# A change to a kernel

A Trainium2 kernel in Tile. Each change is traced through the code before it is run; then its result is given, and at the end why.

## The inputs

From the reference program:

~~~python
D_MODEL = 1024
BATCH = 1
SEQ = 2048
DEPTH = 1
CHUNK = 64
POOL_WIDTH = 1024
POOL_WINDOWS = (2, 4, 8, 16)
POOL_GROUPS = len(POOL_WINDOWS)
POOL_GROUP_WIDTH = POOL_WIDTH // POOL_GROUPS
HGRN_WIDTH = 1024
HGRN_EXPAND = 128
HGRN_HEADS = HGRN_WIDTH // HGRN_EXPAND
HGRN_HEAD_V = HGRN_WIDTH // HGRN_HEADS
MIX_WIDTH = POOL_WIDTH + HGRN_WIDTH
IN_WIDTH = 2 * POOL_WIDTH + 4 * HGRN_WIDTH
EPS = 1e-6
kernel_name = "hybrid_pool_hgrn2_adaln_block"
_drawn_inputs = setup_inputs
def setup_inputs(seed: int = 0) -> dict:
    key = jax.random.key(seed)
    ks = jax.random.split(key, 12)
    f32 = jnp.float32
    x = jax.random.normal(ks[0], (BATCH, SEQ, D_MODEL), f32)
    c = jax.random.normal(ks[1], (BATCH, D_MODEL), f32)
    norm_pre_w = 1.0 + 0.05 * jax.random.normal(ks[2], (DEPTH, D_MODEL), f32)
    ada_w = 0.5 * D_MODEL ** -0.5 * jax.random.normal(ks[3], (DEPTH, D_MODEL, 3 * D_MODEL), f32)
    ada_b = 0.01 * jax.random.normal(ks[4], (DEPTH, 3 * D_MODEL), f32)
    w_in = D_MODEL ** -0.5 * jax.random.normal(ks[5], (DEPTH, D_MODEL, IN_WIDTH), f32)
    pool_w = POOL_GROUP_WIDTH ** -0.5 * jax.random.normal(
        ks[6], (DEPTH, POOL_GROUPS, POOL_GROUP_WIDTH, POOL_GROUP_WIDTH), f32)
    pool_scale = 1.0 + 0.05 * jax.random.normal(ks[7], (DEPTH, POOL_WIDTH), f32)
    hgrn_lower_bounds = 0.5 * jax.random.normal(ks[8], (DEPTH, HGRN_WIDTH), f32)
    hgrn_norm_w = 1.0 + 0.05 * jax.random.normal(ks[9], (DEPTH, HGRN_HEAD_V), f32)
    w_out = MIX_WIDTH ** -0.5 * jax.random.normal(ks[10], (DEPTH, MIX_WIDTH, D_MODEL), f32)
    norm_post_w = 1.0 + 0.05 * jax.random.normal(ks[11], (DEPTH, D_MODEL), f32)
    return {"x": x, "c": c, "norm_pre_w": norm_pre_w, "ada_w": ada_w, "ada_b": ada_b,
            "w_in": w_in, "pool_w": pool_w, "pool_scale": pool_scale,
            "hgrn_lower_bounds": hgrn_lower_bounds, "hgrn_norm_w": hgrn_norm_w,
            "w_out": w_out, "norm_post_w": norm_post_w}
def setup_inputs(seed=0):
    import zlib
    import numpy as np
    out = dict(_drawn_inputs(seed))
    spreads = {}
    factors = {'ada_b': 4.513, 'pool_scale': 5.579, 'hgrn_norm_w': 4.362, 'norm_post_w': 3.601}
    for name, (base, spread) in spreads.items():
        noise = np.random.default_rng([zlib.crc32(name.encode()), seed]).standard_normal(out[name].shape)
        drawn = base * np.exp(spread * noise) if base else spread * noise
        out[name] = __import__('jax').numpy.asarray(drawn.astype(out[name].dtype))
    for name, factor in factors.items():
        out[name] = (out[name] * factor).astype(out[name].dtype)
    return out
~~~

## The kernel

This version passes the check below.

~~~python
from contextlib import nullcontext
import numpy as np
import concourse.bacc as bacc
import concourse.bass as bass
from concourse import mybir
from concourse.bass_utils import run_bass_kernel_spmd
from concourse.masks import make_identity
from concourse.tile import TileContext
F32 = mybir.dt.float32
F32R = mybir.dt.float32r
BF16 = mybir.dt.bfloat16
U8 = mybir.dt.uint8
AF = mybir.ActivationFunctionType
ALU = mybir.AluOpType
PSUM = bass.MemoryType.PSUM
DRAM = bass.MemoryType.DRAM
P = 128
D = 1024
KB = D // P
KH = KB // 2
T = 2048
DEPTH = 1
HALF = 1024
BLK = 512
C = 128
NC_ = BLK // C
HEADS = 8
WINDOWS = (2, 4, 8, 16)
GW = 256
EPS = 1e-6
U0, G0, Q0, F0, V0, H0 = 0, 1024, 2048, 3072, 4096, 5120
MB = 16
L_ = 16
def view(ap, offset, dims):
    return bass.AP(tensor=ap.tensor, offset=ap.offset + offset, ap=[ap.ap[0]] + [list(d) for d in dims])
def build(nc, tc, a):
    w_in = a["w_in"][0].rearrange("(k p) n -> p k n", p=P)
    w_out = a["w_out"][0].rearrange("(k p) n -> p k n", p=P)
    ada_w = a["ada_w"][0].rearrange("(p j) n -> p j n", j=KB)
    x = a["x"][0]
    out = a["out"][0]
    with tc.tile_pool(name="dram", bufs=1, space=DRAM) as dram, \
            tc.tile_pool(name="const", bufs=1) as cp, \
            tc.tile_pool(name="big", bufs=1) as big, \
            tc.tile_pool(name="psum", bufs=1, space=PSUM) as pp:
        wup = dram.tile([D, D], F32, name="wup")
        mix = dram.tile([T // P, P, MB, P], F32, name="mix")
        hsd = dram.tile([8, P, KH, BLK], F32, name="hsd")
        gnrow = dram.tile([1, D], F32, name="gnrow")
        wos = [dram.tile([4, P, KH, BLK], F32, name=f"wos{i}") for i in range(2)]
        ypart = dram.tile([T // P, P, D], F32, name="ypart")
        wsd = [dram.tile([7, P, 2, BLK], F32, name=f"wsd{i}") for i in range(3 * KB)]
        def s_tile(name, shape=(P, 2, BLK), dt=F32R):
            return big.tile(list(shape), dt, name=name, tag="s", bufs=28)
        def w_tile(name):
            return big.tile([P, 2, BLK], F32R, name=name, tag="w", bufs=6)
        def raw_tile(name, shape, dt=F32):
            return big.tile(shape, dt, name=name, tag="raw", bufs=1)
        def bank(tag, shape=(P, BLK)):
            bufs = {"mm": 3, "lv": 2, "o": 1, "kv": 1, "tp": 1}[tag]
            return pp.tile(list(shape), F32, name="ps_" + tag, tag="ps_" + tag, bufs=bufs)
        ident = cp.tile([P, P], F32, name="ident")
        make_identity(nc, ident)
        ones = cp.tile([P, P], F32, name="ones")
        nc.vector.memset(ones, 1.0)
        mhalf = cp.tile([P, 4], F32, name="mhalf")
        nc.vector.memset(mhalf, -0.5)
        rc = cp.tile([P, 4, 16], F32, name="rc")
        for g, w in enumerate(WINDOWS):
            for t in range(w - 1):
                nc.gpsimd.memset(rc[:, g, t:t + 1], float(np.float32(w) / np.float32(t + 1)))
        accs = []
        for i in range(2):
            t_ = cp.tile([P, NC_, C], F32, name=f"attn{i}")
            d_ = cp.tile([P, NC_, 32], F32, name=f"diag{i}")
            nc.gpsimd.memset(t_, 0.0)
            nc.gpsimd.memset(d_, 0.0)
            accs.append((t_, d_))
        state = [cp.tile([P, P], F32, name=f"state{h}") for h in range(HEADS)]
        halo = cp.tile([P, KB, L_], F32, name="halo")
        nc.gpsimd.memset(halo, 0.0)
        vec = cp.tile([P, 64], F32, name="vec")
        af = cp.tile([P, KB], F32, name="af")
        lb = cp.tile([P, KB], F32, name="lb")
        omlb = cp.tile([P, KB], F32, name="omlb")
        nomlb = cp.tile([P, KB], F32, name="nomlb")
        def rstd_of(ss, n, inv):
            nc.gpsimd.tensor_scalar(ss, ss, inv, EPS, ALU.mult, ALU.add)
            nc.gpsimd.tensor_tensor(ss, ss, mhalf[:, 0:n], ALU.pow)
        loads = []
        def load(dst, src):
            with tc.issue_after(loads[-1]) if loads else nullcontext():
                loads.append(nc.sync.dma_start(dst, src).ins)
        def modulate(eng, dst, src, k):
            if eng is nc.scalar:
                return nc.scalar.activation(dst, src, AF.Identity, scale=af[:, k:k + 1], bias=sh[:, k:k + 1])
            else:
                eng.tensor_scalar(dst, src, af[:, k:k + 1], sh[:, k:k + 1], ALU.mult, ALU.add)
        def part(hi, lo, raw):
            nc.scalar.copy(hi, raw)
            nc.vector.tensor_tensor(lo, raw, hi.bitcast(F32), ALU.subtract)
        wsp_cm = tc.tile_pool(name="wsp", bufs=1)
        wsp = wsp_cm.__enter__()
        ws_cm = tc.tile_pool(name="ws", bufs=1)
        ws = ws_cm.__enter__()
        def short(name, tag, bufs=1, n=BLK, pool=None):
            return (pool or wsp).tile([P, n], F32, name=name, tag=tag, bufs=bufs)
        masks = {0: cp.tile([P, 32], U8, name="mask0"), 1: cp.tile([P, 16], U8, name="mask1")}
        for q in range(4):
            qs = slice(q * 32, (q + 1) * 32)
            nc.vector.tensor_copy(masks[0][qs], ident[qs, qs])
            nc.vector.tensor_copy(masks[1][qs], ident[qs, qs].rearrange("p (n two) -> p n two", two=2)[:, :, 0])
        mt = wsp.tile([P, 64], F32, name="mt", tag="hx", bufs=2)
        for m in (2, 4, 8, 16):
            n = 64 // m
            mv = mt.rearrange("p (n m) -> p n m", m=m)
            nc.gpsimd.memset(mt, 1.0)
            nc.gpsimd.affine_select(out=mv, in_=mv, compare_op=ALU.is_ge, fill=0.0, base=0,
                                    pattern=[[-2 * m, n], [0, m]], channel_multiplier=1)
            nc.gpsimd.affine_select(out=mv, in_=mv, compare_op=ALU.is_ge, fill=0.0, base=m - 1,
                                    pattern=[[2 * m, n], [0, m]], channel_multiplier=-1)
            masks[m] = cp.tile([P, 16], U8, name=f"mask{m}")
            for q in range(4):
                qs = slice(q * 32, (q + 1) * 32)
                nc.vector.tensor_copy(masks[m][qs], mt[qs, q * 16:(q + 1) * 16])
        wup_v = wup.rearrange("(k p) n -> p k n", p=P)
        names = ("A11", "S1", "S2", "A12", "S3", "S4", "A22")
        S = {}
        stage = {(b, h): [s_tile("xn", dt=F32) for _ in range(2)] for b in range(2) for h in range(2)}
        stage[1, 1][1] = ws.tile([P, 2, BLK], F32, name="xn", tag="qk", bufs=4)
        def operand(raws):
            r = []
            for raw in raws:
                hi, lo = s_tile("hi"), s_tile("lo")
                for k in range(2):
                    part(hi[:, k], lo[:, k], raw[:, k])
                    r.append((hi[:, k], lo[:, k]))
            return r
        def fold_pool(g):
            raws = [s_tile("uraw", (P, 4, GW), F32) for _ in range(2)]
            for k4 in range(2):
                load(raws[k4], w_in[:, k4 * 4:k4 * 4 + 4, U0 + g * GW:U0 + (g + 1) * GW])
            pw = ws.tile([P, 2, GW], F32, name="pw", tag="f", bufs=2)
            load(pw, a["pool_w"][0, g].rearrange("(b p) n -> p b n", p=P))
            wo = [s_tile("wo", (P, 4, GW), F32) for _ in range(2)]
            for k4 in range(2):
                wuT = wsp.tile([P, 2, BLK], F32, name="wuT", tag="x1", bufs=1) if g >= 2 else \
                    big.tile([P, 2, BLK], F32, name="wuT", tag="w", bufs=6)
                for b in range(2):
                    ps = bank("lv")
                    for k in range(4):
                        nc.tensor.transpose(ps[:, k * P:(k + 1) * P], raws[k4][:, k, b * P:(b + 1) * P], ident)
                    nc.scalar.copy(wuT[:, b], ps)
                for k2 in range(0, 4, 2):
                    ps = bank("mm", (P, 2, GW))
                    for k in range(2):
                        for b in range(2):
                            nc.tensor.matmul(ps[:, k], wuT[:, b, (k2 + k) * P:(k2 + k + 1) * P], pw[:, b],
                                             start=b == 0, stop=b == 1)
                    nc.scalar.copy(wo[k4][:, k2:k2 + 2], ps)
            def store():
                for k4 in range(2):
                    nc.sync.dma_start(wup_v[:, k4 * 4:k4 * 4 + 4, g * GW:(g + 1) * GW], wo[k4])
            return store
        ct = cp.tile([P, KB], F32, name="ct")
        load(ct, a["c"][0].rearrange("(p j) -> p j", j=KB))
        rows = wsp.tile([P, P], F32, name="rows", tag="w0", bufs=2)
        nc.vector.memset(rows, 0.0)
        nc.scalar.dma_start(rows[0:8], a["norm_pre_w"][0].rearrange("(k p) -> k p", p=P))
        nc.scalar.dma_start(rows[8:32], a["ada_b"][0].rearrange("(k p) -> k p", p=P))
        nc.scalar.dma_start(rows[32:40], a["hgrn_lower_bounds"][0].rearrange("(k p) -> k p", p=P))
        nc.scalar.dma_start(rows[40:48], a["pool_scale"][0].rearrange("(k p) -> k p", p=P))
        nc.scalar.dma_start(rows[48:49], a["hgrn_norm_w"])
        b0 = cp.tile([P, KB], F32, name="b0")
        mx = cp.tile([P, KB], F32, name="mx")
        sm = cp.tile([P, KB], F32, name="sm")
        vps = bank("tp", (P, P))
        nc.tensor.transpose(vps, rows, ident)
        nc.vector.tensor_copy(vec, vps[:, 0:64])
        nc.vector.tensor_copy(b0, vec[:, 32:40])
        nc.vector.tensor_copy(mx, b0)
        nc.vector.tensor_tensor(b0, b0, mx, ALU.subtract)
        nc.scalar.activation(b0, b0, AF.Exp)
        nc.vector.tensor_copy(sm, b0)
        nc.vector.reciprocal(sm, sm)
        nc.vector.tensor_tensor(sm, b0, sm, ALU.mult)
        nc.vector.tensor_tensor(lb, sm, sm, ALU.subtract)
        nc.vector.tensor_scalar(omlb, lb, -1.0, 1.0, ALU.mult, ALU.add)
        nc.vector.tensor_scalar(nomlb, lb, 1.0, -1.0, ALU.mult, ALU.add)
        sc = cp.tile([P, KB], F32, name="sc")
        nc.scalar.activation(sc, ct, AF.Sigmoid)
        nc.vector.tensor_tensor(sc, sc, ct, ALU.mult)
        acc = [ws.tile([P, D], F32, name="acc", tag="qk", bufs=4) for _ in range(2)]
        def ada_part(half, j0):
            for j in range(j0, j0 + 2):
                t_ = s_tile("ada", (P, D), F32)
                load(t_, ada_w[:, j, half * D:(half + 1) * D])
                with tc.high_priority():
                    if j == 0:
                        nc.vector.tensor_scalar(acc[half], t_, sc[:, 0:1], None, ALU.mult)
                    else:
                        nc.vector.scalar_tensor_tensor(acc[half], t_, sc[:, j:j + 1], acc[half], ALU.mult, ALU.add)
        def first_x(s):
            xt = [s_tile("xt", (P, D), F32) for _ in range(2)]
            for i in range(2):
                load(xt[i], x[s * 256 + i * P:s * 256 + (i + 1) * P])
            with tc.high_priority():
                ss = wsp.tile([P, 2], F32, name="ss", tag="ss", bufs=4)
                for i in range(2):
                    junk = wsp.tile([P, D], BF16, name="junk", tag="junk", bufs=1)
                    nc.scalar.activation(junk, xt[i], AF.Square, accum_out=ss[:, i:i + 1])
                rstd_of(ss, 2, 1.0 / D)
                for i in range(2):
                    nc.vector.tensor_scalar(xt[i], xt[i], ss[:, i:i + 1], None, ALU.mult)
                for k in range(0, KB, 2):
                    ps = bank("kv" if k % 4 else "tp", (P, 2, 2 * P))
                    for kk in range(2):
                        for i in range(2):
                            nc.tensor.transpose(ps[:, kk, i * P:(i + 1) * P], xt[i][:, (k + kk) * P:(k + kk + 1) * P], ident)
                    nc.scalar.copy(stage[s // 2, k // KH][k % KH // 2][:, :, s % 2 * 256:(s % 2 + 1) * 256], ps)
        folded = [fold_pool(0), fold_pool(1)]
        for j in range(0, KB, 2):
            ada_part(1, j)
        for s in range(4):
            first_x(s)
        for j in range(0, KB, 2):
            ada_part(0, j)
        mod = bank("o", (P, 2, KB))
        sh = cp.tile([P, KB], F32, name="sh")
        with tc.high_priority():
            for half in (1, 0):
                for k in range(KB):
                    nc.tensor.matmul(mod[:, half, k:k + 1], acc[half][:, k * P:(k + 1) * P], ones[:, 0:1],
                                     start=True, stop=True)
                if half:
                    nc.vector.tensor_tensor(af, mod[:, 1], vec[:, 16:24], ALU.add)
                    nc.vector.scalar_tensor_tensor(af, af, 1.0, vec[:, 0:8], ALU.add, ALU.mult)
                else:
                    shifted = nc.vector.tensor_tensor(sh, mod[:, 0], vec[:, 8:16], ALU.add).ins
        def granule(no, parts, ld=nc.sync.dma_start, begin=None):
            raw = raw_tile("wraw", [P, KB, 2 * P])
            for i, (src, c0) in enumerate(parts):
                ld(raw[:, :, i * P:(i + 1) * P], src[:, :, c0:c0 + P])
            B11, B12 = raw[:, 0:KH, 0:P], raw[:, 0:KH, P:]
            B21, B22 = raw[:, KH:, 0:P], raw[:, KH:, P:]
            def put(src, i):
                w = w_tile("w")
                wv = w.rearrange("p s (k n) -> p s k n", n=P)
                part(wv[:, 0], wv[:, 1], src)
                if begin:
                    folded.append(lambda: nc.sync.dma_start(wsd[no][i], w.bitcast(F32)))
                else:
                    nc.sync.dma_start(wsd[no][i], w.bitcast(F32))
                return wv
            r = {}
            r[0] = put(B11, 0)
            if begin:
                r[3] = put(B21, 3)
            nc.gpsimd.tensor_tensor(B11, B12, B11, ALU.subtract)
            with tc.issue_after(shifted) if begin else nullcontext():
                r[1] = put(B11, 1)
            nc.gpsimd.tensor_tensor(B12, B22, B12, ALU.subtract)
            nc.gpsimd.tensor_tensor(B11, B22, B11, ALU.subtract)
            r[2] = put(B11, 2)
            if not begin:
                r[3] = put(B21, 3)
            r[4] = put(B12, 4)
            r[5] = put(B22, 5)
            nc.gpsimd.tensor_tensor(B21, B21, B11, ALU.subtract)
            with tc.issue_after(begin) if begin else nullcontext():
                r[6] = put(B21, 6)
            return r
        def granule_again(no):
            pair = raw_tile("wpair", [P, 2, 2, BLK], F32R)
            nc.sync.dma_start(pair.bitcast(F32), wsd[no][0:2].rearrange("o p s n -> p o s n"))
            r = [pair[:, 0], pair[:, 1]]
            for i in range(2, 7):
                w = w_tile("w")
                nc.sync.dma_start(w.bitcast(F32), wsd[no][i])
                r.append(w)
            return [w.rearrange("p s (k n) -> p s k n", n=P) for w in r]
        side = []
        pace = [0.0, 1.0]
        def beside(groups, delay=0):
            side.extend([lambda: None] * delay + groups)
            pace[:] = [0.0, (len(side) + 1) / 27]
        def tick():
            pace[0] += pace[1]
            while pace[0] >= 1 and side:
                pace[0] -= 1
                side.pop(0)()
        def drain():
            while side:
                side.pop(0)()
        def product(ps, w, s, start):
            for k in range(KH):
                tick()
                for a_, b_ in ((0, 0), (0, 1), (1, 0)):
                    nc.tensor.matmul(ps, w[:, a_, k], s[k][b_], start=start and k == a_ == b_ == 0,
                                     stop=k == KH - 1 and a_ == 1, skip_group_check=not start)
        def quad(W, c12, c21, c22, begin=None, out=False):
            X, Z, Y = bank("mm"), bank("mm"), bank("mm")
            product(X, W[0], S["A11"], True)
            with tc.high_priority():
                nc.scalar.copy(c21, X)
            if begin:
                product(X, W[3], S["A12"], False)
                begin()
            product(Z, W[1], S["S1"], True)
            with tc.high_priority():
                if out:
                    nc.vector.tensor_tensor(c22, Z, c21, ALU.add)
                else:
                    nc.scalar.copy(c22, Z)
                    nc.gpsimd.tensor_tensor(c22, c22, c21, ALU.add)
            product(Y, W[2], S["S2"], True)
            with tc.high_priority():
                nc.vector.tensor_tensor(c12, Y, c21, ALU.add)
            if not begin:
                product(X, W[3], S["A12"], False)
            product(Y, W[4], S["S3"], False)
            with tc.high_priority():
                nc.vector.tensor_tensor(c22, Y, c22, ALU.add)
            product(Z, W[5], S["S4"], False)
            with tc.high_priority():
                nc.vector.tensor_tensor(c12, Z, c12, ALU.add)
            product(Y, W[6], S["A22"], False)
            with tc.high_priority():
                nc.vector.tensor_tensor(c21, Y, c21, ALU.add)
            return X
        def first_block():
            for n in ("A11", "A12"):
                S[n] = []
                for j in range(2):
                    hi, lo = s_tile("hi"), s_tile("lo")
                    for k in range(2):
                        kb = (n == "A12") * KH + 2 * j + k
                        t_ = stage[0, kb // KH][j][:, k]
                        last = modulate(nc.scalar, hi[:, k], t_, kb)
                        modulate(nc.gpsimd if k else nc.vector, t_, t_, kb)
                        nc.vector.tensor_tensor(lo[:, k], t_, hi[:, k].bitcast(F32), ALU.subtract)
                        S[n].append((hi[:, k], lo[:, k]))
            return last.ins
        def first_sums():
            A11, A12, A21, A22 = stage[0, 0], stage[0, 1], stage[1, 0], stage[1, 1]
            S1 = [s_tile("s1", dt=F32) for _ in range(2)]
            for j in range(2):
                for k in range(2):
                    for h, t_ in ((0, A21[j][:, k]), (1, A22[j][:, k])):
                        modulate(nc.scalar if h == 0 else nc.gpsimd if k else nc.vector, t_, t_, h * KH + 2 * j + k)
                    nc.vector.tensor_tensor(S1[j][:, k], A21[j][:, k], A22[j][:, k], ALU.add)
                    nc.gpsimd.tensor_tensor(A21[j][:, k], A11[j][:, k], A21[j][:, k], ALU.subtract)
                    nc.vector.tensor_tensor(A11[j][:, k], S1[j][:, k], A11[j][:, k], ALU.subtract)
            S["S1"] = operand(S1)
            S["S2"] = operand(A11)
            for j in range(2):
                for k in range(2):
                    nc.gpsimd.tensor_tensor(A12[j][:, k], A12[j][:, k], A11[j][:, k], ALU.subtract)
            S["S3"] = operand(A21)
            S["S4"] = operand(A12)
            S["A22"] = operand(A22)
        def second_sums(i):
            n = P // 2
            xt = wsp.tile([P, D], F32, name="x1", tag="x1", bufs=1)
            for b in range(2):
                t = HALF + b * BLK + i * n
                nc.sync.dma_start(xt[b * n:(b + 1) * n], x[t:t + n])
            ss = wsp.tile([P, 1], F32, name="ss1", tag="ss1", bufs=2)
            junk = wsp.tile([P, D], BF16, name="junk", tag="junk", bufs=1)
            def normalise():
                nc.scalar.activation(junk, xt, AF.Square, accum_out=ss)
                rstd_of(ss, 1, 1.0 / D)
                nc.vector.tensor_scalar(xt, xt, ss, None, ALU.mult)
            def group(k4):
                ps = bank("tp", (P, 2, 2, P))
                for k in range(2):
                    for j in range(2):
                        kk = k4 + k + j * KH
                        nc.tensor.transpose(ps[:, k, j], xt[:, kk * P:(kk + 1) * P], ident)
                for k in range(2):
                    hc = short("hc", "hc", n=2 * P).rearrange("p (j t) -> p j t", t=n)
                    hs = short("hs", "hs", n=2 * P).rearrange("p (j t) -> p j t", t=n)
                    for j in range(2):
                        to = hc[:, 2 * j:2 * j + 2].rearrange("p b t -> p (b t)")
                        modulate(nc.scalar, to, ps[:, k, j], k4 + k + j * KH)
                    A11, A21, A12, A22 = (hc[:, j] for j in range(4))
                    S1, S2, S3, S4 = (hs[:, j] for j in range(4))
                    nc.gpsimd.tensor_tensor(S1, A21, A22, ALU.add)
                    nc.gpsimd.tensor_tensor(S2, S1, A11, ALU.subtract)
                    nc.gpsimd.tensor_tensor(S3, A11, A21, ALU.subtract)
                    nc.gpsimd.tensor_tensor(S4, A12, S2, ALU.subtract)
                    for j, t_ in ((0, hc), (4, hs)):
                        nc.sync.dma_start(hsd[j:j + 4, :, k4 + k, i * n:(i + 1) * n].rearrange("j p t -> p j t"), t_)
            return [normalise, lambda: None, lambda: group(0), lambda: None, lambda: group(2)]
        def load_sums():
            of = {"A11": 0, "A12": 2, "A22": 3, "S1": 4, "S2": 5, "S3": 6, "S4": 7}
            for n in names:
                raws = [s_tile("sum", dt=F32), ws.tile([P, 2, BLK], F32, name="sum", tag="qk", bufs=4) if n == names[-1] else s_tile("sum", dt=F32)]
                for j, raw in enumerate(raws):
                    nc.sync.dma_start(raw, hsd[of[n], :, 2 * j:2 * j + 2])
                S[n] = operand(raws)
        def gate_row():
            gn = wsp.tile([P, D], F32, name="gn", tag="x1", bufs=1)
            got = []
            def fetch(j, n):
                t_ = short("adag", "junk")
                nc.sync.dma_start(t_, ada_w[:, j, 2 * D + n * BLK:2 * D + (n + 1) * BLK])
                got.append(t_)
            def add(j, n):
                ns = slice(n * BLK, (n + 1) * BLK)
                t_ = got.pop(0)
                if j == 0:
                    nc.vector.tensor_scalar(gn[:, ns], t_, sc[:, 0:1], None, ALU.mult)
                else:
                    nc.vector.scalar_tensor_tensor(gn[:, ns], t_, sc[:, j:j + 1], gn[:, ns], ALU.mult, ALU.add)
                n = 2 * j + n + 1
                if n < 2 * KB:
                    fetch(n // 2, n % 2)
            def total(n):
                ns = slice(n * 2 * P, (n + 1) * 2 * P)
                b_, w_ = (short("rowb", tag, n=2 * P)[0:1] for tag in ("hc", "hs"))
                nc.sync.dma_start(b_, a["ada_b"][:, 2 * D + n * 2 * P:2 * D + (n + 1) * 2 * P])
                nc.sync.dma_start(w_, a["norm_post_w"][:, ns])
                ps = bank("lv", (P, 2 * P))
                nc.tensor.matmul(ps, ones, gn[:, ns], start=True, stop=True)
                nc.vector.tensor_tensor(b_, ps[0:1], b_, ALU.add)
                nc.vector.tensor_tensor(b_, b_, w_, ALU.mult)
                nc.sync.dma_start(gnrow[:, ns], b_)
            fetch(0, 0)
            return [lambda i=i: add(i // 2, i % 2) for i in range(2 * KB)] + [lambda i=i: total(i) for i in range(4)]
        def store_mix(kb, t0, src):
            j = t0 // P
            nc.sync.dma_start(mix[j:j + NC_, :, kb].rearrange("j p t -> p j t"), src.rearrange("p (j t) -> p j t", t=P))
        def pool_block(kb, t0, ue, last_ue, gate, pre):
            g = kb // 2
            win = WINDOWS[g]
            L = win - 1
            sg = short("sg", "og", 3)
            with tc.high_priority():
                nc.scalar.activation(sg, gate, AF.Sigmoid)
                nc.vector.tensor_tensor(sg, gate, sg, ALU.mult)
            nc.gpsimd.tensor_copy(ue[:, 0:L_], last_ue)
            s_ = short("s_", "w0", 2, n=L_ + BLK)
            nc.vector.tensor_tensor(s_[:, 2:], ue[:, 2:], ue[:, 1:-1], ALU.add)
            d = 2
            while d < win:
                s2 = short("s2", "wh", n=L_ + BLK)
                lo_ = 2 * d
                nc.vector.tensor_tensor(s2[:, lo_:], s_[:, lo_:], s_[:, lo_ - d:-d], ALU.add)
                s_, d = s2, 2 * d
                if d < win:
                    s3 = short("s3", "w0", 2, n=L_ + BLK)
                    lo_ = 2 * d
                    nc.vector.tensor_tensor(s3[:, lo_:], s_[:, lo_:], s_[:, lo_ - d:-d], ALU.add)
                    s_, d = s3, 2 * d
            if t0 == 0:
                nc.vector.tensor_tensor(s_[:, L_:L_ + L], s_[:, L_:L_ + L], rc[:, g, 0:L], ALU.mult)
            dd = s_[:, L_:]
            nc.vector.scalar_tensor_tensor(dd, dd, 1.0 / win, ue[:, L_:], ALU.mult, ALU.subtract)
            nc.vector.tensor_tensor(sg, sg, dd, ALU.mult)
            store_mix(kb, t0, sg)
        def pool_step(kb, base, W):
            ue = [short("ue", "vc", 2, L_ + BLK) for _ in range(2)]
            gx = short("gx", "hx", 2)
            X = quad(W, ue[0][:, L_:], gx, ue[1][:, L_:])
            pool_block(kb, base, ue[0], halo[:, kb], X, None)
            pool_block(kb, base + BLK, ue[1], ue[0][:, BLK:], gx, None)
            nc.gpsimd.tensor_copy(halo[:, kb], ue[1][:, BLK:])
        def fq_step(hd, W, begin=None):
            qk = [ws.tile([P, 2, BLK], F32, name="qk", tag="qk", bufs=4) for _ in range(2)]
            fs = [short("f", "f", 2, pool=ws) for _ in range(2)]
            X = quad(W, qk[0][:, 0], fs[1], qk[1][:, 0], begin)
            nc.scalar.activation(fs[0], X, AF.Sigmoid)
            nc.scalar.activation(fs[1], fs[1], AF.Sigmoid)
            r = []
            for b in range(2):
                f, Q, K = fs[b], qk[b][:, 0], qk[b][:, 1]
                nc.scalar.activation(K, f, AF.Identity, scale=nomlb[:, hd:hd + 1], bias=omlb[:, hd:hd + 1])
                nc.scalar.activation(f, f, AF.Identity, scale=omlb[:, hd:hd + 1], bias=lb[:, hd:hd + 1])
                tcn = short("tcn", "tcn", 2, pool=ws)
                td = ws.tile([P, NC_], F32, name="td", tag="td", bufs=4)
                tm = {1: f}
                o, src, n = 0, f, BLK
                while n > NC_:
                    sv = src.rearrange("p (n two) -> p n two", two=2)
                    n //= 2
                    dst = tcn[:, o:o + n] if n > NC_ else td
                    nc.gpsimd.tensor_tensor(dst, sv[:, :, 0], sv[:, :, 1], ALU.mult)
                    tm[BLK // n] = dst
                    src, o = dst, o + n
                r.append((qk[b], tm))
            return r
        def attn_unit(hd, b, qk, tm):
            attn, diag = accs[b]
            Q, K = qk[:, 0], qk[:, 1]
            f = tm[1]
            def sums(w, m):
                n = 32 >> m
                ps = bank("lv", (P, NC_ * n))
                for q in range(4):
                    nc.tensor.matmul(ps[q * 32:(q + 1) * 32], ones[:, 0:32], view(w, q * n, [(4 * n, NC_), (1, n)]),
                                     start=True, stop=True)
                dst = diag if m == 0 else view(diag[:, 0, :], 1, [(32, NC_), (2, n)])
                mk = view(masks[m][:, :], 0, [(0, NC_), (1, n)])
                nc.vector.copy_predicated(dst, mk, ps.rearrange("p (c t) -> p c t", t=n))
            w0 = short("w0", "w0", 2)
            nc.vector.tensor_tensor(w0, Q, K, ALU.mult)
            nc.vector.tensor_tensor(Q, Q, f, ALU.mult)
            odd = []
            def same():
                sums(w0, 0)
                Qp, Kp = (t_.rearrange("p (n two) -> p n two", two=2) for t_ in (Q, K))
                odd.append(short("w1", "w0", 2, n=BLK // 2))
                nc.gpsimd.tensor_tensor(odd[0], Qp[:, :, 1], Kp[:, :, 0], ALU.mult)
            def neighbour():
                sums(odd[0], 1)
                update(1)
            def place(m, data):
                n = 16 // m
                dst = view(diag[:, 0, :], m, [(32, NC_), (2 * m, n), (1, m)])
                mk = view(masks[m][:, :], 0, [(0, NC_), (m, n), (1, m)])
                nc.vector.copy_predicated(dst, mk, view(data, 0, [(16, NC_), (m, n), (1, m)]))
            def update(m):
                n = BLK // (2 * m)
                tv = tm[m]
                if m == 1:
                    dst = view(Q, 1, [(BLK - 1, 2), (2, n)])
                    t_ = view(tv[:, 0:1], 0, [(1, 2), (2, n)])
                else:
                    dst = view(Q, m, [(BLK - m, 2), (2 * m, n), (1, m)])
                    t_ = view(tv[:, 0:1], 0, [(1, 2), (2, n), (0, m)])
                nc.vector.tensor_tensor(dst, dst, t_, ALU.mult)
            def level(m):
                ps = bank("lv", (P, NC_ * 16))
                for c in range(NC_):
                    for q in range(4):
                        t = c * C + q * 32
                        nc.tensor.matmul(ps[q * 32:(q + 1) * 32, c * 16:(c + 1) * 16], K[:, t:t + 32],
                                         view(Q, t + m, [(2 * m, 16 // m), (1, m)]), start=True, stop=True)
                place(m, ps)
                update(m)
                if m == 16:
                    for q in range(4):
                        qs = slice(q * 32, (q + 1) * 32)
                        nc.scalar.copy(attn[qs, :, qs], diag[qs])
            def level32():
                ps = bank("lv", (P, NC_, 32))
                for c in range(NC_):
                    for q in (0, 2):
                        t = c * C + q * 32
                        nc.tensor.matmul(ps[q * 32:(q + 1) * 32, c], K[:, t:t + 32], Q[:, t + 32:t + 64],
                                         start=True, stop=True)
                for q in (0, 2):
                    eng = nc.vector.tensor_copy if q else nc.scalar.copy
                    qs = slice(q * 32, (q + 1) * 32)
                    eng(attn[qs, :, (q + 1) * 32:(q + 2) * 32], ps[qs])
                update(32)
            def level64():
                ps = bank("lv", (P, NC_, 64))
                for c in range(NC_):
                    t = c * C
                    nc.tensor.matmul(ps[0:64, c], K[:, t:t + 64], Q[:, t + 64:t + 128], start=True, stop=True)
                nc.scalar.copy(attn[0:64, :, 64:128], ps[0:64])
                update(64)
            return [same, neighbour, *(lambda m=m: level(m) for m in (2, 4, 8, 16)), level32, level64]
        def hv_step(W):
            vc = [short("vc", "vc", 2, L_ + BLK) for _ in range(2)]
            gx = short("gx", "hx", 2)
            X = quad(W, vc[0][:, 0:BLK], gx, vc[1][:, 0:BLK])
            r = []
            for b in range(2):
                pre = gx if b else X
                g = short("g", "g", 2, pool=ws)
                nc.scalar.activation(g, pre, AF.Sigmoid)
                nc.vector.tensor_tensor(g, pre, g, ALU.mult)
                r.append((vc[b], g))
            return r
        def out_unit(hd, t0, b, qk, tm, vc, g):
            first = t0 == 0
            Q, K = qk[:, 0], qk[:, 1]
            attn, td = accs[b][0], tm[C]
            kd = ws.tile([P, NC_, P], F32, name="kd", tag="kd", bufs=2)
            v = ws.tile([P, NC_, P], F32, name="v", tag="v", bufs=2)
            og = short("og", "og", 3).rearrange("p (c v) -> p c v", v=P)
            kv = []
            def turn(dst, src):
                ps = bank("tp", (P, NC_, P))
                for c in range(NC_):
                    nc.tensor.transpose(ps[:, c], src[:, c * C:(c + 1) * C], ident)
                nc.scalar.copy(dst, ps)
            def outer():
                kv.append(bank("kv", (P, NC_, P)))
                for c in range(NC_):
                    nc.tensor.matmul(kv[0][:, c], kd[:, c], v[:, c], start=True, stop=True)
            def chunks():
                sx = ws.tile([P, NC_ - 1, P], F32, name="sx", tag="sx", bufs=1)
                st = state[hd]
                ops = bank("o", (P, NC_, P))
                for c in range(NC_):
                    s_in = st if c == 0 else sx[:, c - 1]
                    s_out = st if c == NC_ - 1 else sx[:, c]
                    zero = first and c == 0
                    nc.tensor.matmul(ops[:, c], attn[:, c], v[:, c], start=True, stop=zero)
                    if not zero:
                        nc.tensor.matmul(ops[:, c], Q[:, c * C:(c + 1) * C], s_in, start=False, stop=True)
                        nc.vector.scalar_tensor_tensor(s_out, s_in, td[:, c:c + 1], kv[0][:, c], ALU.mult, ALU.add)
                    else:
                        nc.vector.tensor_copy(s_out, kv[0][:, c])
                ss = ws.tile([P, NC_], F32, name="ss", tag="ss", bufs=4)
                for c in range(NC_):
                    nc.scalar.activation(og[:, c], ops[:, c], AF.Square, accum_out=ss[:, c:c + 1])
                rstd_of(ss, NC_, 1.0 / P)
                nc.vector.tensor_tensor(og, ops, view(ss, 0, [(1, NC_), (0, P)]), ALU.mult)
            def gated():
                ps = bank("tp", (P, NC_, P))
                for c in range(NC_):
                    nc.tensor.transpose(ps[:, c], og[:, c], ident)
                nc.vector.tensor_tensor(g, ps.rearrange("p c t -> p (c t)"), g, ALU.mult)
                store_mix(KB + hd, t0, g)
            return (lambda: turn(kd, K)), (lambda: turn(v, vc)), outer, chunks, gated
        def out_units(hd, base, fq, vg):
            (k0, v0, o0, c0, g0), (k1, v1, o1, c1, g1) = (
                out_unit(hd, base + b * BLK, b, *fq[b], *vg[b]) for b in range(2))
            no = lambda: None
            return [k0, v0, k1, o0, v1, c0, no, o1, no, g0, c1, no, no, no, g1]
        fin = []
        def out_scale(g, k):
            return vec[:, 48:49] if g else vec[:, 40 + k:41 + k]
        def out_sums(g, k, c):
            n = 2 * P
            got = []
            def fetch():
                t_ = wsp.tile([P, 4, n], F32, name="x1", tag="x1", bufs=1)
                got.append(t_)
                for h in range(2):
                    src = w_out[:, g * KB + k + h * KH].rearrange("p (n c) -> p n c", n=2)
                    nc.sync.dma_start(t_[:, 2 * h:2 * h + 2], src[:, :, c * n:(c + 1) * n])
            def scale():
                t_, = got
                for h in range(2):
                    nc.scalar.activation(t_[:, 2 * h:2 * h + 2], t_[:, 2 * h:2 * h + 2], AF.Copy, scale=out_scale(g, k + h * KH))
            def sums():
                t_, = got
                B11, B12, B21, B22 = (t_[:, q] for q in range(4))
                nc.gpsimd.tensor_tensor(B11, B12, B11, ALU.subtract)
                nc.gpsimd.tensor_tensor(B12, B22, B12, ALU.subtract)
                nc.gpsimd.tensor_tensor(B22, B22, B11, ALU.subtract)
                nc.gpsimd.tensor_tensor(B21, B21, B22, ALU.subtract)
                nc.sync.dma_start(wos[g][:, :, k, c * n:(c + 1) * n].rearrange("o p c -> p o c"), t_)
            no = lambda: None
            return [fetch, no, no, no, scale, sums, no]
        def load_out(g):
            r = {}
            for name, t in (("A11", None), ("S1", 0), ("S2", 3), ("A12", None), ("S3", 1), ("S4", None), ("A22", 2)):
                r[name] = []
                for j in range(2):
                    raw = fin[0].tile([P, 2, BLK], F32, name="oraw", tag="px", bufs=5)
                    hi, lo = s_tile("hi"), s_tile("lo")
                    if t is None:
                        kb = 2 * j + (name != "A11") * KH
                        ns = slice((name == "S4") * BLK, (name == "S4") * BLK + BLK)
                        nc.sync.dma_start(raw, w_out[:, g * KB + kb:g * KB + kb + 2, ns])
                    else:
                        nc.sync.dma_start(raw, wos[g][t, :, 2 * j:2 * j + 2])
                    for k in range(2):
                        if t is None:
                            sc_ = out_scale(g, kb + k)
                            nc.scalar.activation(hi[:, k], raw[:, k], AF.Copy, scale=sc_)
                            nc.vector.scalar_tensor_tensor(lo[:, k], raw[:, k], sc_, hi[:, k].bitcast(F32),
                                                           ALU.mult, ALU.subtract)
                        else:
                            part(hi[:, k], lo[:, k], raw[:, k])
                        r[name].append((hi[:, k], lo[:, k]))
            return r
        def mix_granule(g, p_):
            raw = raw_tile("mraw", [P, 2, KB, P])
            for i in range(2):
                nc.sync.dma_start(raw[:, i], mix[2 * p_ + i][:, g * KB:(g + 1) * KB])
            A11, A12, A21, A22 = (raw[:, i, h * KH:(h + 1) * KH] for i in range(2) for h in range(2))
            S1 = wsp.tile([P, KH, P], F32, name="S1", tag="hx", bufs=2)
            def put(src):
                w = w_tile("m")
                wv = w.rearrange("p s (k n) -> p s k n", n=P)
                part(wv[:, 0], wv[:, 1], src)
                return wv
            r = [put(A11)]
            nc.gpsimd.tensor_tensor(S1, A21, A22, ALU.add)
            r.append(put(S1))
            nc.gpsimd.tensor_tensor(S1, S1, A11, ALU.subtract)
            nc.gpsimd.tensor_tensor(A21, A11, A21, ALU.subtract)
            r.append(put(S1))
            r.append(put(A12))
            r.append(put(A21))
            nc.gpsimd.tensor_tensor(S1, A12, S1, ALU.subtract)
            r.append(put(S1))
            r.append(put(A22))
            return r
        steps = []
        for half in range(2):
            for hd in range(HEADS):
                steps.append((half, "fq", hd))
                behind = hd - 1 - half
                if behind >= 0:
                    steps.append((half, "pool", behind))
                if half == 0 and hd == HEADS - 1:
                    steps.append((half, "pool", hd))
                steps.append((half, "hv", hd))
            steps += [] if half == 0 else [(half, "pool", KB - 2), (half, "pool", KB - 1)]
        def columns(step):
            half, what, n = step
            if what == "fq":
                return (w_in, F0 + n * P), (w_in, Q0 + n * P)
            if what == "hv":
                return (w_in, H0 + n * P), (w_in, V0 + n * P)
            return (w_in, G0 + n * P), (wup_v, n * P)
        def weights(step, ld=nc.sync.dma_start, begin=None):
            no = ("fq", "hv", "pool").index(step[1]) * KB + step[2]
            return granule_again(no) if step[0] else granule(no, columns(step), ld, begin)
        with tc.high_priority():
            begun = first_block()
        W = weights(steps[0], load, begun)
        def second_block():
            folded.append(fold_pool(2))
            folded.append(fold_pool(3))
            with tc.issue_after(loads[-1]):
                for store in folded:
                    store()
            first_sums()
        def mixed(units):
            return [f for pair in zip(*units) for f in pair]
        heads = None
        for i, step in enumerate(steps):
            half, what, n = step
            base = half * HALF
            if i and steps[i - 1][0] != half:
                load_sums()
            nxt = weights(steps[i + 1]) if 0 < i < len(steps) - 1 else None
            if i == len(steps) - 1:
                nxt = mix_granule(0, 0)
                O = load_out(0)
            if half == 0 and (what == "hv" and n < HEADS - 1 or what == "pool" and n == HEADS - 1):
                beside(second_sums(n), 2)
            if half == 1 and what == "hv" and n in (2, 3):
                row = gate_row() if n == 2 else row[10:]
                beside(row[:10])
            if half == 1 and what == "hv" and n >= 4:
                beside(out_sums(0, n - 4, 0) + out_sums(0, n - 4, 1))
            if what == "fq":
                fq = fq_step(n, W, None if i else second_block)
                nxt = nxt or weights(steps[1])
                drain()
                beside(mixed([attn_unit(n, b, *fq[b]) for b in range(2)]), 2)
            elif what == "hv":
                vg = hv_step(W)
                drain()
                beside(out_units(n, base, fq, vg))
            else:
                pool_step(n, base, W)
                drain()
            W = nxt
            if half == 1 and what == "pool" and n == HEADS - 2:
                ws_cm.__exit__(None, None, None)
                fin_cm = tc.tile_pool(name="fin", bufs=1)
                fin.append(fin_cm.__enter__())
        todo = [(g, p_) for g in range(2) for p_ in range(T // P // 2)]
        M = nxt
        for i, (g, p_) in enumerate(todo):
            if p_ == 0:
                S.update(load_out(1) if g else O)
            if g and p_ == 0:
                gn = wsp.tile([P, D], F32, name="gnb", tag="x1", bufs=1)
                nc.sync.dma_start(gn, gnrow[0].partition_broadcast(P))
            nxt = mix_granule(*todo[i + 1]) if i + 1 < len(todo) else None
            y = [fin[0].tile([P, D], F32, name="y", tag="y", bufs=4) for _ in range(2)]
            if g:
                parts = [fin[0].tile([P, D], F32, name="yp", tag="px", bufs=5) for _ in range(2)]
                for t in range(2):
                    nc.sync.dma_start(parts[t], ypart[2 * p_ + t])
            X = quad(M, y[0][:, BLK:], y[1][:, 0:BLK], y[1][:, BLK:], out=True)
            M = nxt
            with tc.high_priority():
                nc.scalar.copy(y[0][:, 0:BLK], X)
            if g == 0:
                for f in out_sums(1, p_ % 4, p_ // 4):
                    f()
                for t in range(2):
                    nc.sync.dma_start(ypart[2 * p_ + t], y[t])
                continue
            final = i == len(todo) - 1
            for t in range(2):
                ts = slice((2 * p_ + t) * P, (2 * p_ + t + 1) * P)
                for n in (t, 1 - t):
                    ns = slice(n * BLK, (n + 1) * BLK)
                    nc.vector.tensor_tensor(y[t][:, ns], y[t][:, ns], parts[t][:, ns], ALU.add)
                xt = fin[0].tile([P, D], F32, name="xf", tag="px", bufs=5)
                nc.sync.dma_start(xt, x[ts])
                ss = wsp.tile([P, 1], F32, name="ss1", tag="ss1", bufs=2)
                junk = wsp.tile([P, D], BF16, name="junk", tag="junk", bufs=1)
                nc.scalar.activation(junk, y[t], AF.Square, accum_out=ss)
                rstd_of(ss, 1, 1.0 / D)
                for n in range(2):
                    ns = slice(n * BLK, (n + 1) * BLK)
                    nc.vector.scalar_tensor_tensor(y[t][:, ns], y[t][:, ns], ss, gn[:, ns], ALU.mult, ALU.mult)
                    (nc.vector if final else nc.gpsimd).tensor_tensor(y[t][:, ns], y[t][:, ns], xt[:, ns], ALU.add)
                    if final:
                        nc.sync.dma_start(out[ts, ns], y[t][:, ns])
                if not final:
                    nc.sync.dma_start(out[ts], y[t])
        fin_cm.__exit__(None, None, None)
        wsp_cm.__exit__(None, None, None)
def kernel(x, c, norm_pre_w, ada_w, ada_b, w_in, pool_w, pool_scale,
           hgrn_lower_bounds, hgrn_norm_w, w_out, norm_post_w):
    arrays = dict(x=x, c=c, norm_pre_w=norm_pre_w, ada_w=ada_w, ada_b=ada_b, w_in=w_in, pool_w=pool_w,
                  pool_scale=pool_scale, hgrn_lower_bounds=hgrn_lower_bounds, hgrn_norm_w=hgrn_norm_w,
                  w_out=w_out, norm_post_w=norm_post_w)
    arrays = {k: np.ascontiguousarray(np.asarray(v)) for k, v in arrays.items()}
    nc = bacc.Bacc("TRN2", target_bir_lowering=False, num_devices=1, dynamic_dma_scratch_size=1024)
    a = {k: nc.dram_tensor(k, v.shape, mybir.dt.from_np(v.dtype), kind="ExternalInput").ap()
         for k, v in arrays.items()}
    a["out"] = nc.dram_tensor("out_0_dram", arrays["x"].shape, F32, kind="ExternalOutput").ap()
    with TileContext(nc, schedule_with_timeline_sim=True) as tc:
        build(nc, tc, a)
    r = run_bass_kernel_spmd(nc, [arrays], core_ids=[0])
    return r.results[0]["out_0_dram"]
~~~

## The check

Each version is built for the chip and then run in the instruction-level simulator with its race detector on. The run must end, and the outputs must be finite and agree with the reference within bounds. A version can fail by a data race, a semaphore race, a deadlock, NaN or inf, wrong values, a read of memory that it has not written, or a refusal by the build. The simulator fills memory that was never written with NaN and refuses most reads of bytes that still belong to an earlier tile. Tile gives a tile its slot at its first write; tiles of one tag take their slots in the order in which the code first writes them, while other ready work may be reordered; a deadlock over slots is found when the kernel is built. The race detector takes semaphore waits and drains, with what follows from them, as order. Queue order serves between TensorE's matmuls and transposes, except in the row-tile case below; on another engine it does not order a compute instruction's write after an earlier compute instruction's read, whatever the distance. It also counts as data races, when nothing orders them, two engines on one PSUM bank and 32-partition quadrant, reads included; two matmuls from different row tiles of one tiling mode into one bank and quadrant; and two Pool instructions in which different Q7 cores both read or both write the same 16 partitions, the cores being counted from each operand's start partition. A wait on an engine's compute instruction covers its earlier compute instructions. Most reads of SBUF or PSUM bytes last written under another tensor's name are refused, padding included.

## Change 1, to the kernel above

~~~diff
--- before.py
+++ after.py
@@ -720,11 +720,6 @@
             begun = first_block()
         W = weights(steps[0], load, begun)
         def second_block():
-            folded.append(fold_pool(2))
-            folded.append(fold_pool(3))
-            with tc.issue_after(loads[-1]):
-                for store in folded:
-                    store()
             first_sums()
         def mixed(units):
             return [f for pair in zip(*units) for f in pair]
@@ -747,7 +742,12 @@
                 beside(out_sums(0, n - 4, 0) + out_sums(0, n - 4, 1))
             if what == "fq":
                 fq = fq_step(n, W, None if i else second_block)
-                nxt = nxt or weights(steps[1])
+                if i == 0:
+                    nxt = weights(steps[1], load)
+                    folded.extend([fold_pool(2), fold_pool(3)])
+                    with tc.issue_after(loads[-1]):
+                        for store in folded:
+                            store()
                 drain()
                 beside(mixed([attn_unit(n, b, *fq[b]) for b in range(2)]), 2)
             elif what == "hv":
~~~

### Trace

1. The hunks, in order.
- Hunk 1: `second_block`, run as `begin` inside step 0's `quad`, loses `fold_pool(2)`, `fold_pool(3)` and the loop over `folded`. Only `first_sums()` stays.
- Hunk 2: at `i == 0`, after `fq_step`, `weights(steps[1], load)` runs, then both folds, then the stores under `tc.issue_after(loads[-1])`. The DMAs of step 1's `wraw` (tag "raw", 1 slot) now join the `loads` chain. Tag "w" (6 slots) is also involved.

2. Does dropping `nxt or weights(steps[1])` leave any step without weights? For `0 < i < len(steps) - 1`, `nxt` comes from `weights(steps[i + 1])`. The last step is a pool step and takes `mix_granule(0, 0)`. Only `i == 0` had `None`, and it is now filled inside the `if`. Closed.

3. Is step 1's source ready? The first entries of `steps` are (0,fq,0), (0,hv,0), (0,fq,1), (0,pool,0). Step 1's columns are H0 and V0 of `w_in`, an input. The first reader of `wup_v` is pool 0, whose weights are traced at i=2, after the stores. Closed for RAW order.

4. Which "w" slots does granule 0 hold? `fold_pool(0)` and `fold_pool(1)` take two `wuT` each, and those four are freed after their matmuls. The begin-granule then calls `put` in the order r0, r3, r1, r2, r4, r5, r6. The first six fill all 6 slots, so r6 needs one of them released. Each is read by the matmuls of step 0, and by the deferred `folded.append(lambda: nc.sync.dma_start(wsd[no][i], w.bitcast(F32)))`. A release depends on every accessor, so r6's first write waits for at least one deferred store.

5. When can a deferred store issue? It sits on `nc.sync` under `issue_after(loads[-1])`, so it comes after that load. Before the change, `loads[-1]` was the `pw` load of `fold_pool(3)`, chained behind granule 0's own loads and needing nothing from r6. After it, `loads[-1]` is still that `pw` load, but the chain now runs: granule 0's `wraw` loads, step 1's two `wraw` loads, uraw and `pw` of fold 2, uraw and `pw` of fold 3. Each load carries an edge to the one before, from `with tc.issue_after(loads[-1])`.

6. Can step 1's `wraw` load start? `raw_tile` has `bufs=1`, so the load needs granule 0's `wraw` released. The last readers of that tile are in `r[6] = put(B21, 6)`, where `part` reads `B21`. Writing r6 needs a "w" slot (step 4). The ring is: step 1 `wraw` load → release of granule 0's `wraw` → r6's `part` → release of one of r0..r5 → its deferred `wsd` store → fold 3's `pw` load → fold 2's loads → step 1 `wraw` load. No link can be bypassed: the `wuT` slots are already spent, and all six stores sit behind the same edge. This is a cycle over slots and issue edges.

7. Do the moved folds have "s" slots on their own account? `first_block` makes `hi`,`lo` for A11 and A12: 2 names × 2 j × 2 = 8 tiles. `first_sums` makes S1, S2, S3, S4 and A22 through `operand`, 4 tiles each: 20. The total is 28, the whole tag. These tiles are read by every `product` of half 0, and `S` is first replaced by `load_sums`. The folds' `uraw` and `wo` now come after all 28 in tag order, so a `uraw` slot opens only when half 0's products on some operand are done. Those include `quad` of (0,pool,4), whose weights read `wup` columns from `fold_pool(2)`. Even step 0 needs r6, which waits on stores behind those `uraw` loads. This is a second cycle, independent of the "raw" one. Before the change, the folds were traced ahead of `first_sums`, while slots were still turning over.

8. Remaining places. `wuT` of the folds uses "x1" and `pw` uses "f", now after step 0's `f` tiles. No shape or operand changes. `pw` follows two `f` tiles, whose readers end in step 0's attention units traced later, while the stores wait on `pw`.

9. Weighing. The cycles of steps 6 and 7 hold on every schedule and are met during slot allocation, before any simulation of values. No race or wrong value can be reached first. The forecast is a deadlock over slots, found when the kernel is built.

Verdict before the run: it deadlocks (chance of passing: 2 in 100).

### Result

The version deadlocked.

~~~text
DeadlockException: Deadlock detected!
Tile wraw_845 (needed by I-846, InstDMACopy from kernel.py::93) is waiting for a slot of tag 'raw' of pool 'big' (bufs=1); all of that tag's slots are held by wraw_609.
Tile w_634 (needed by I-635, InstTensorCopy from kernel.py::100) is waiting for a slot of tag 'w' (without tag= or offset=, a tile's tag is its name) of pool 'big' (bufs=6); all of that tag's slots are held by w_612, w_615, w_619, w_624, w_627, w_630.
Tile lo_732 (needed by I-734, InstTensorTensor from kernel.py::101) is waiting for a slot of tag 's' of pool 'big' (bufs=28); all of that tag's slots are held by hi_577, hi_585, hi_593, hi_601, hi_691, hi_697, hi_703, hi_709, hi_719, hi_725, hi_731, lo_578, lo_586, lo_594, lo_602, lo_692, lo_698, lo_704, lo_710, lo_720, lo_726, wo_250, wo_251, wo_308, wo_309, xn_207, xn_208, xn_211.
If the tiles on a line above must be live at the same time, raise bufs= for their tag or give some of them another tag.
  line 821, in kernel: with TileContext(nc, schedule_with_timeline_sim=True) as tc:
~~~

## Why change 1 failed

Another version passed the same check. Against the failing version (the hunks that bear on the fault; one other is left out):

~~~diff
--- before.py
+++ after.py
@@ -162,6 +161,35 @@
                 for k4 in range(2):
                     nc.sync.dma_start(wup_v[:, k4 * 4:k4 * 4 + 4, g * GW:(g + 1) * GW], wo[k4])
             return store
+        def fold_beside(g, *tags):
+            raws = [s_tile("uraw", (P, 4, GW), F32) for _ in range(2)]
+            for k4 in range(2):
+                load(raws[k4], w_in[:, k4 * 4:k4 * 4 + 4, U0 + g * GW:U0 + (g + 1) * GW])
+            pw = wsp.tile([P, 2, GW], F32, name="pw", tag="hx", bufs=2)
+            load(pw, a["pool_w"][0, g].rearrange("(b p) n -> p b n", p=P))
+            got = {}
+            def turn(k4, b):
+                if b == 0:
+                    got[k4] = wsp.tile([P, 2, BLK], F32, name="wuT", tag="x1", bufs=1)
+                ps = bank("lv")
+                for k in range(4):
+                    nc.tensor.transpose(ps[:, k * P:(k + 1) * P], raws[k4][:, k, b * P:(b + 1) * P], ident)
+                nc.scalar.copy(got[k4][:, b], ps)
+            def fold(k4, k2, tag):
+                ps = bank("kv" if k2 else "o", (P, 2, GW))
+                for k in range(2):
+                    for b in range(2):
+                        nc.tensor.matmul(ps[:, k], got[k4][:, b, (k2 + k) * P:(k2 + k + 1) * P], pw[:, b],
+                                         start=b == 0, stop=b == 1)
+                wo = (wsp if tag == "og" else ws).tile([P, 2, GW], F32, name="wo", tag=tag, bufs=3 if tag == "og" else 2)
+                nc.scalar.copy(wo, ps)
+                k0 = 4 * k4 + k2
+                nc.sync.dma_start(wup_v[:, k0:k0 + 2, g * GW:(g + 1) * GW], wo)
+            r = []
+            for k4 in range(2):
+                r += [lambda k4=k4: turn(k4, 0), lambda k4=k4: turn(k4, 1)]
+                r += [lambda k4=k4: fold(k4, 0, tags[k4]), lambda k4=k4: fold(k4, 2, tags[k4])]
+            return r
         ct = cp.tile([P, KB], F32, name="ct")
         load(ct, a["c"][0].rearrange("(p j) -> p j", j=KB))
         rows = wsp.tile([P, P], F32, name="rows", tag="w0", bufs=2)
@@ -720,7 +748,13 @@
             begun = first_block()
         W = weights(steps[0], load, begun)
         def second_block():
+            pieces = fold_beside(2, "v", "g") + fold_beside(3, "kd", "og")
+            with tc.issue_after(loads[-1]):
+                for store in folded:
+                    store()
             first_sums()
+            beside(pieces)
+            pace[1] = len(pieces) / 19
         def mixed(units):
             return [f for pair in zip(*units) for f in pair]
         heads = None
@@ -742,12 +776,7 @@
                 beside(out_sums(0, n - 4, 0) + out_sums(0, n - 4, 1))
             if what == "fq":
                 fq = fq_step(n, W, None if i else second_block)
-                if i == 0:
-                    nxt = weights(steps[1], load)
-                    folded.extend([fold_pool(2), fold_pool(3)])
-                    with tc.issue_after(loads[-1]):
-                        for store in folded:
-                            store()
+                nxt = nxt or weights(steps[1])
                 drain()
                 beside(mixed([attn_unit(n, b, *fq[b]) for b in range(2)]), 2)
             elif what == "hv":
~~~

The rule comes from the code and the message: a slot returns only after every accessor of its tile, and each `load` is issued after the one before it.

At `i == 0`, `weights(steps[1], load)` puts step 1's `wraw` loads in that chain, ahead of the loads of folds 2 and 3. All deferred stores in `folded` wait for the chain's last entry, fold 3's `pw` load. Two rings follow.
- Raw and w: wraw_845 needs wraw_609, which is last read for `r[6] = put(B21, 6)`. That put needs w_634. All six "w" slots, w_612 to w_630, wait for deferred `wsd` stores, which wait behind wraw_845.
- s: the 28 holders are 11 `hi`, 10 `lo`, 4 `wo` and 3 `xn`. The four `wo` of folds 0 and 1 leave only by their own stores in `folded`, which wait for the same `pw` load. The later folds' `uraw` take slots after lo_732, which itself waits for one.

The passing kernel avoided both: `nxt or weights(steps[1])` used unchained DMAs, and the folds preceded `first_sums()`.

The repair restores that line. Its `fold_beside`, called before the stores and `first_sums()`, again puts the later folds' loads ahead of both, while their transposes and matmuls run later, beside the products. It also moves the later folds' `wo` out of "s". This removes both rings, a cure. The first hunk printed only defines `fold_beside`.

On a chip. The build stops while the instructions are being ordered, so no program exists and nothing reaches a chip.

The trace in hindsight. One clause of step 7 is wrong as worded: each `product` reads one operand, and it is each `quad` of half 0 that reads all seven. Its conclusion stands. Steps 5 and 6 decided it: the chained step 1 load, granule 0's raw slot, `r[6]`, six "w" slots and their deferred stores form exactly the ring in the message's first two lines. Step 4's order r0, r3, r1, r2, r4, r5, r6 recounts correctly, and so does step 7's 8 + 20 = 28.

Step 7 left out a holder: the four `wo` of folds 0 and 1, which already stop lo_732 inside `first_sums()`. Its own ring, `uraw` behind 28 lasting operands, follows from the code but is not named in the message, where those `uraw` do not appear. The passing version does not have it, since its `uraw` come before `first_sums()`. Step 8's wait of `pw` on tag "f" is likewise not shown; the repair uses "hx".

To carry over. When a DMA is added to an issue chain that deferred stores wait on, check whether its destination slot can be freed only after one of those stores. When folds move past other users of a full tag, recount who still holds its slots at that point.
